# A change to a kernel

A Trainium2 kernel in Tile for eight cores. Each change is traced through the code before it is run; then its result is given, and at the end why.

## The inputs

From the reference program:

~~~python
D_MODEL = 1024
BATCH = 1
SEQ = 1024
DEPTH = 1
EPS = 1e-6
DN_HEADS = 8
DN_DK = 128
DN_DV = 128
DN_QK_WIDTH = DN_HEADS * DN_DK
DN_WIDTH = DN_HEADS * DN_DV
CONV_K = 4
CHUNK = 64
DIL_CONFIGS = ((128, 1), (512, 4), (2048, 16))
HEADS_PER_GROUP = 4
ATTN_HEADS = HEADS_PER_GROUP * len(DIL_CONFIGS)
ATTN_HEAD_DIM = 64
ATTN_WIDTH = ATTN_HEADS * ATTN_HEAD_DIM
ATTN_BLOCK = 128
IN_SPLITS = (DN_QK_WIDTH, DN_QK_WIDTH, DN_WIDTH, DN_WIDTH, DN_HEADS, DN_HEADS,
             ATTN_WIDTH, ATTN_WIDTH, ATTN_WIDTH, ATTN_WIDTH, D_MODEL, D_MODEL)
N_IN = sum(IN_SPLITS)
kernel_name = "hybrid_gated_deltanet_dilated_attn_block"
_drawn_inputs = setup_float32
def setup_float32(seed: int = 0) -> dict:
    key = jax.random.key(0)
    ks = jax.random.split(key, 16)
    f32 = jnp.float32
    d = D_MODEL
    x = jax.random.normal(ks[0], (BATCH, SEQ, d), f32)
    c = jax.random.normal(ks[1], (BATCH, d), f32)
    norm_w = 1.0 + 0.02 * jax.random.normal(ks[2], (DEPTH, d), f32)
    ada_w = jax.random.normal(ks[3], (DEPTH, d, 3 * d), f32) * d ** -0.5
    ada_b = 0.01 * jax.random.normal(ks[4], (DEPTH, 3 * d), f32)
    w_in = jax.random.normal(ks[5], (DEPTH, d, N_IN), f32) * d ** -0.5
    conv_w = jax.random.normal(ks[6], (DEPTH, CONV_K, 2 * DN_QK_WIDTH + DN_WIDTH), f32) * CONV_K ** -0.5
    a_log = jnp.log(jax.random.uniform(ks[7], (DEPTH, DN_HEADS), f32, 1.0, 16.0))
    dt = jnp.exp(jax.random.uniform(ks[8], (DEPTH, DN_HEADS), f32, np.log(1e-3), np.log(1e-1)))
    dt_bias = dt + jnp.log(-jnp.expm1(-dt))
    dn_norm_w = 1.0 + 0.02 * jax.random.normal(ks[9], (DEPTH, DN_DV), f32)
    w_proj_a = jax.random.normal(ks[10], (DEPTH, DN_WIDTH, d), f32) * DN_WIDTH ** -0.5
    w_proj_b = jax.random.normal(ks[11], (DEPTH, ATTN_WIDTH, d), f32) * ATTN_WIDTH ** -0.5
    w_out = jax.random.normal(ks[12], (DEPTH, d, d), f32) * d ** -0.5
    final_norm_w = 1.0 + 0.02 * jax.random.normal(ks[13], (d,), f32)
    return {"x": x, "c": c, "norm_w": norm_w, "ada_w": ada_w, "ada_b": ada_b, "w_in": w_in,
            "conv_w": conv_w, "a_log": a_log, "dt_bias": dt_bias, "dn_norm_w": dn_norm_w,
            "w_proj_a": w_proj_a, "w_proj_b": w_proj_b, "w_out": w_out, "final_norm_w": final_norm_w}
def setup_float32(seed=0):
    import zlib
    import numpy as np
    out = dict(_drawn_inputs(seed))
    spreads = {}
    factors = {'norm_w': 6.119, 'ada_b': 7.57, 'dn_norm_w': 22.413, 'final_norm_w': 7.445}
    for name, (base, spread) in spreads.items():
        noise = np.random.default_rng([zlib.crc32(name.encode()), seed]).standard_normal(out[name].shape)
        drawn = base * np.exp(spread * noise) if base else spread * noise
        out[name] = __import__('jax').numpy.asarray(drawn.astype(out[name].dtype))
    for name, factor in factors.items():
        out[name] = (out[name] * factor).astype(out[name].dtype)
    return out
def setup_inputs():
    return {k: jnp.asarray(v).astype(jnp.bfloat16) for k, v in setup_float32(0).items()}
~~~

## The kernel

This version passes the check below.

~~~python
import numpy as np
import ml_dtypes
from concourse import mybir, bass
from concourse.libnrt import PhysicalAddress
from concourse.replica_groups import get_dma_mask_from_physical, logical_to_physical_core_id
bf = mybir.dt.bfloat16
f32 = mybir.dt.float32
AF = mybir.ActivationFunctionType
OP = mybir.AluOpType
X = mybir.AxisListType.X
CORES = ("core_a", "core_b", "hbm")
GROUPS = [list(range(8))]
NEG = -1.0e30
def input_shard_spec():
    return {"ada_w": (None, None, CORES), "ada_b": (None, CORES)}
def _constants():
    s = np.arange(128)[:, None]
    i = np.arange(128)[None, :]
    eye = (s == i)
    le = (s <= i)
    gt = (s > i)
    def sib(m):
        return (s // m == i // m) & (s % m < m // 2) & (i % m >= m // 2)
    blocks = [eye, le, gt, -1.0 * gt, s // 2 == i // 2, np.ones((128, 128))] + [sib(m) for m in (16, 32, 64, 128)]
    blocks += [(sib(m).T)[:, np.arange(128) % m < m // 2] for m in (4, 8)]
    cst = np.concatenate([b.astype(np.float32) for b in blocks], axis=1)
    same = (s % 4) == (i % 4)
    low = i <= s
    up = i >= s
    am = [np.where(m, 0.0, NEG) for m in (up, low, same, same & low)]
    cst = np.concatenate([cst] + am, axis=1).astype(ml_dtypes.bfloat16)
    perm = [(s == 64 * h + i // 2) & (i % 2 == r) for h in range(2) for r in range(2)]
    perm += [(s // 2 == i % 64) & (i // 64 == h) & (s % 2 == r) for r in range(2) for h in range(2)]
    cst = np.concatenate([cst] + perm, axis=1).astype(ml_dtypes.bfloat16)
    x = np.arange(384)[None, :]
    per = []
    for p in range(2):
        d = 2 * s + p + 128 - x
        per.append(np.where((d >= 0) & (d <= 128), 0.0, NEG))
    per = np.concatenate(per, axis=0).astype(ml_dtypes.bfloat16)
    sel = np.concatenate([s < 64, s >= 64], axis=0).astype(np.float32)
    return cst, per, sel
def to_rank0(arm):
    r = arm.logical % 8
    base = arm.logical - r
    dst = logical_to_physical_core_id(base, 0)
    masks = [get_dma_mask_from_physical(logical_to_physical_core_id(base + q, 0), dst) for q in range(8)]
    return r, PhysicalAddress.from_phys(dst), masks
def kernel(tc, ins, outs):
    nc = tc.nc
    out = outs[0]
    V, A, G, T = nc.vector, nc.scalar, nc.gpsimd, nc.tensor
    pid = nc.partition_id()
    cst_np, per_np, sel_np = _constants()
    cst_d = nc.inline_tensor(cst_np, name="cst_tab")
    per_d = nc.inline_tensor(per_np, name="per_tab")
    sel_d = nc.inline_tensor(sel_np, name="sel_tab")
    par = pid % 2
    jh = pid // 2
    w_in = ins["w_in"]
    from contextlib import ExitStack
    with ExitStack() as es:
        P = es.enter_context(tc.sbuf_pool(name="sb", bufs=1))
        PSD = es.enter_context(tc.psum_pool(name="psd", bufs=3))
        PSF = es.enter_context(tc.psum_pool(name="psf", bufs=2))
        PA = es.enter_context(tc.psum_pool(name="pa", bufs=3))
        share = {"rhsb": "ada", "Mn": "wdn1", "MT": "raw1", "MoT5": "dgx", "AT": "ksq", "Qe": "Yf0", "Sst": "wdn1",
                 "osq": "raw1", "ozw": "MoT2", "rst": "MoT3", "yT": "dgx", "glI": "wdn0", "qd": "wdn2", "aT": "raw0", "qsq": "raw2",
                 "t1": "wdn2", "pxs": "Yf3", "mgT": "wdn0", "xf": "UW", "ybn": "dcw", "xown": "wdn3", "z2": "Yf2"}
        def sb(shape, dt, name):
            return P.tile(shape, dt, name=name, tag=share.get(name, name))
        def psd(shape=(128, 512), dt=f32):
            return PSD.tile(list(shape), dt, name="pd", tag="pd")
        def psf(shape=(128, 512), dt=f32):
            return PSF.tile(list(shape), dt, name="pf", tag="pf")
        def pa(shape=(128, 512), dt=f32):
            return PA.tile(list(shape), dt, name="pa_", tag="pa_")
        def dma(out_, in_):
            nc.sync.dma_start(out=out_, in_=in_)
        A.preload_act_table(AF.Silu)
        crow = sb([8, 128], bf, "crow")
        dma(crow[:], ins["c"][0, :].rearrange("(k p) -> k p", p=128))
        idt = sb([128, 128], bf, "idt")
        dma(idt[:], cst_d[:, 0:128])
        ada = sb([128, 8, 384], bf, "ada")
        sm = sb([11, 128], bf, "sm")
        smc = sb([13, 128], bf, "smc")
        xx = [sb([128, 4, 1024], bf, f"xx{i}") for i in range(2)]
        def xt(r):
            return xx[r // 4][:, r % 4, :]
        def xload(*rs):
            for r in rs:
                dma(xt(r), ins["x"][0, r * 128:(r + 1) * 128, :])
        xload(0, 1, 2)
        dma(sm[0:3, :], ins["ada_b"][0, :].rearrange("(k p) -> k p", p=128))
        for q in range(2):
            dma(ada[:, 4 * q:4 * q + 4, :], ins["ada_w"][0, 512 * q:512 * q + 512, :].rearrange("(k p) n -> p k n", p=128))
        dma(sm[3:11, :], ins["norm_w"][0, :].rearrange("(k p) -> k p", p=128))
        xload(3)
        for n, o in enumerate((0, 1024, 2048)):
            dma(smc[4 * n:4 + 4 * n, :], ins["conv_w"][0, :, bass.ds(pid * 128 + o, 128)])
        dma(smc[12:13, :], ins["dn_norm_w"][0:1, :])
        xload(4, 5)
        pt = psd((128, 8), bf)
        T.transpose(pt[:], crow[:], idt[0:8, 0:8])
        sc = sb([128, 8], bf, "sc")
        start = ExitStack()
        start.enter_context(tc.manual_schedule(engines={mybir.EngineType.Activation, mybir.EngineType.DVE}))
        silu_c = A.activation(sc[:], pt[:], AF.Silu)
        A.preload_act_table_set("natural_log_exp_and_others")
        eps = sb([128, 2], f32, "eps")
        V.memset(eps[:, 0:1], 1e-6)
        V.memset(eps[:, 1:2], 4 * 0.016384e-6)
        ssx = sb([128, 8], f32, "ssx")
        rsx = sb([128, 8], f32, "rsx")
        def stat(r, eng):
            jk = P.tile([128, 1024], bf, name="jk", tag="pT", bufs=3)
            if eng is A:
                A.activation(jk[:], xt(r), AF.Square, accum_out=ssx[:, r:r + 1])
            else:
                V.scalar_tensor_tensor(jk[:], in0=xt(r), scalar=1.0, in1=xt(r), op0=OP.mult, op1=OP.mult, accum_out=ssx[:, r:r + 1])
        stat(0, A)
        stat(1, V)
        stat(2, A)
        pt = psd((128, 11), bf)
        T.transpose(pt[:], sm[:], idt[0:11, 0:11])
        tm = sb([128, 11], f32, "tm")
        V.tensor_copy(tm[:], pt[:])
        nw = tm[:, 3:11]
        pm = psd()
        for k in range(8):
            for b in range(3):
                lastM = T.matmul(pm[:, 4 * k + b:4 * k + b + 1], lhsT=ada[:, k, b * 128:(b + 1) * 128], rhs=sc[:, k:k + 1], start=True, stop=True)
        warm = pa()
        with tc.issue_after(lastM.ins):
            for _ in range(25):
                T.matmul(warm[:, 0:128], lhsT=idt[:], rhs=idt[:], start=True, stop=True)
        mmine = sb([128, 3], f32, "mmine")
        V.tensor_reduce(mmine[:], pm[:, 0:32].rearrange("p (k b) -> p b k", b=4)[:, 0:3, :], op=OP.add, axis=X)
        V.tensor_tensor(mmine[:], mmine[:], tm[:, 0:3], op=OP.add)
        mod = sb([128, 8, 3], f32, "mod")
        with tc.collective(replica_groups=GROUPS, shared_outs=[mod[:]], sems=1) as cc:
            inc = cc.remote_dma_broadcast_einops(mod[:], mmine[:], remote_sem=cc.sems[0], repeat="R p f -> S p R f")
            cc.wait_inc(cc.sems[0], inc, acquire=[mod[:]])
        V.tensor_copy(xx[1][:, 2:4, 0:3], mmine[:].unsqueeze(1).to_broadcast([128, 2, 3]))
        xload(6, 7)
        wdn = [sb([128, 8, 128], bf, f"wdn{i}") for i in range(4)]
        def wslice(tl, off):
            dma(tl, w_in[0, :, bass.ds(off, tl.shape[-1])].rearrange("(k p) n -> p k n", p=128))
        wslice(wdn[1][:], pid * 128 + 1024)
        wba = sb([128, 8, 2], bf, "wba")
        wslice(wba[:, :, 0:1], pid + 4096)
        wslice(wba[:, :, 1:2], pid + 4104)
        wat = sb([128, 8, 6, 128], bf, "wat")
        QO, KO, VO, ZO = 4112, 4880, 5648, 6416
        order = [(QO, 1), (QO, 2), (QO, 0), (ZO, 0), (ZO, 1), (ZO, 2), (KO, 1), (KO, 2), (VO, 1), (VO, 2), (KO, 0), (VO, 0)]
        jodd = jh % 2
        swap = {2: ZO - QO, 3: QO - ZO, 10: VO - KO, 11: KO - VO}
        def wat_load(n):
            o, g = order[n]
            off = jh * 64 + (o + g * 256)
            if n in swap:
                off = off + jodd * swap[n]
            wslice(wat[:, :, n // 2, (n % 2) * 64:(n % 2) * 64 + 64], off)
        wat_load(10)
        wat_load(11)
        alog = sb([128, 2], bf, "alog")
        dma(alog[:, 0:1], ins["a_log"][0, bass.ds(pid, 1)].partition_broadcast(128))
        dma(alog[:, 1:2], ins["dt_bias"][0, bass.ds(pid, 1)].partition_broadcast(128))
        cst = sb([128, 23 * 128], bf, "cst")
        dma(cst[:], cst_d[:, :])
        def C(n):
            return cst[:, n * 128:(n + 1) * 128]
        ident, tri_le, gt, ngt, bd2, ones = idt[:], C(1), C(2), C(3), C(4), C(5)
        sibm = [None, None, C(6), C(7), C(8), C(9)]
        half = [cst[:, 1280:1344], cst[:, 1344:1408]]
        am12 = cst[:, 11 * 128:15 * 128]
        perm = cst[:, 15 * 128:23 * 128].rearrange("p (k x y n) -> p k x y n", k=2, x=2, y=2)
        wslice(wdn[2][:], pid * 128 + 2048)
        for n in (0, 1, 6, 7, 2, 3):
            wat_load(n)
        pmask = sb([128, 384], bf, "pmask")
        dma(pmask[:], per_d[bass.ds(par * 128, 128), :])
        q0sel = sb([128, 1], f32, "q0sel")
        dma(q0sel[:], sel_d[bass.ds(jodd * 128, 128), :])
        for n in (8, 9, 4, 5):
            wat_load(n)
        wslice(wdn[3][:], pid * 128 + 3072)
        wslice(wdn[0][:], pid * 128)
        wgg = sb([128, 2, 8, 128], bf, "wgg")
        wslice(wgg[:, 0], pid * 128 + 7184)
        wslice(wgg[:, 1], pid * 128 + 8208)
        wpa = sb([128, 8, 1024], bf, "wpa")
        wbA = sb([128, 4, 1024], bf, "wbA")
        wbB = sb([128, 2, 1024], bf, "wbB")
        wpb = ins["w_proj_b"]
        for q in range(4):
            dma(wpa[:, 2 * q:2 * q + 2, :], ins["w_proj_a"][0, 256 * q:256 * q + 256, :].rearrange("(k p) n -> p k n", p=128))
        dma(wbA[0:64, :, :], wpb[0, 256:512, :].rearrange("(j d) n -> d j n", d=64))
        dma(wbA[64:128, :, :], wpb[0, 512:768, :].rearrange("(j d) n -> d j n", d=64))
        wpb0 = wpb[0, 0:256, :].rearrange("(j o d) n -> d o j n", o=2, d=64)
        dma(wbB[64:128, :, :], wpb0[:, 0])
        dma(wbB[0:64, :, :], wpb0[:, 1])
        pba, pk, pg = pa(), pa(), pa()
        raw = [sb([128, 1027], bf, f"raw{n}") for n in range(3)]
        for n in range(3):
            G.memset(raw[n][:, 0:3], 0.0)
        def rawp(n, ps, h):
            pt = ps()
            for k in range(8):
                T.matmul(pt[:], lhsT=wdn[n][:, k, :], rhs=hT[:, k, 512 * h:512 * h + 512], start=(k == 0), stop=(k == 7))
            A.copy(raw[n][:, 3 + 512 * h:3 + 512 * h + 512], pt[:])
        def kraw(pt, h, ks):
            for k in ks:
                T.matmul(pt[:], lhsT=wdn[1][:, k, :], rhs=hT[:, k, 512 * h:512 * h + 512], start=(k == 0), stop=(k == 7))
        def pba_row(r):
            for k in range(8):
                T.matmul(pba[:, 2 * r:2 * r + 2], lhsT=hT[:, k, r * 128:(r + 1) * 128], rhs=wba[:, k, :], start=(k == 0), stop=(k == 7))
        def keep_warm(n):
            for _ in range(n):
                T.matmul(pg[:, 128:256], lhsT=idt[:], rhs=idt[:], start=True, stop=True)
        hT = sb([128, 8, 1024], bf, "hT")
        dgx = sb([128, 8, 128], bf, "dgx")
        modf = mod[:].rearrange("p a b -> p (a b)")
        s1 = sb([128, 8], f32, "s1")
        shiftc = modf[:, 0:8]
        def rstd(r):
            sl = slice(r, r + 4)
            A.activation(rsx[:, sl], ssx[:, sl], AF.Ln, scale=1.0 / 1024, bias=eps[:, 0:1])
            A.activation(rsx[:, sl], rsx[:, sl], AF.Exp, scale=-0.5)
        def diag(r):
            for u in range(r, r + 4):
                d_ = V.tensor_scalar(dgx[:, u, :], ident, rsx[:, u:u + 1], None, op0=OP.mult)
            return d_
        def turn(h, k):
            pt = psf() if k in (3, 4) or (h, k) == (1, 7) else psd()
            for q in range(4):
                r = 4 * h + q
                T.matmul(pt[:, q * 128:(q + 1) * 128], lhsT=xt(r)[:, k * 128:(k + 1) * 128], rhs=dgx[:, r, :], start=True, stop=True)
            if h == 0:
                keep_warm(3)
            if k % 2 == 0:
                return A.activation(hT[:, k, 512 * h:512 * h + 512], pt[:], AF.Identity, scale=s1[:, k:k + 1], bias=shiftc[:, k:k + 1])
            else:
                return V.tensor_scalar(hT[:, k, 512 * h:512 * h + 512], pt[:], s1[:, k:k + 1], shiftc[:, k:k + 1], op0=OP.mult, op1=OP.add)
        stat(3, A)
        stat(4, V)
        rstd(0)
        diag(0)
        V.scalar_tensor_tensor(s1[:], in0=modf[:, 8:16], scalar=1.0, in1=nw, op0=OP.add, op1=OP.mult)
        stat(5, A)
        start2 = ExitStack()
        start2.enter_context(tc.manual_schedule(engines={mybir.EngineType.PE}))
        turn(0, 0)
        turn(0, 1)
        turn(0, 2)
        turn(0, 3)
        stat(6, A)
        stat(7, V)
        pt = psf((128, 13), bf)
        T.transpose(pt[:], smc[:], idt[0:13, 0:13])
        tmc = sb([128, 13], f32, "tmc")
        V.tensor_copy(tmc[:], pt[:])
        turn(0, 4)
        turn(0, 5)
        rstd(4)
        diag(4)
        turn(0, 6)
        turn(0, 7)
        for k in range(5):
            turn(1, k)
        pba_row(0)
        pba_row(1)
        pt0 = psd()
        lastV = turn(1, 5)
        kraw(pt0, 0, range(4))
        lastA = turn(1, 6)
        kraw(pt0, 0, range(4, 8))
        lastV = turn(1, 7)
        A.copy(raw[1][:, 3:515], pt0[:])
        for r in range(2, 8):
            pba_row(r)
        pt1 = psd()
        kraw(pt1, 1, range(8))
        start2.close()
        start.close()
        A.copy(raw[1][:, 515:1027], pt1[:])
        dnw = tmc[:, 12:13]
        dcw = sb([128, 2, 4, 128], bf, "dcw")
        for n in (1, 2):
            for j in range(4):
                G.tensor_tensor(dcw[:, n - 1, j, :], ident, tmc[:, 4 * n + j:4 * n + j + 1].to_broadcast([128, 128]), op=OP.mult)
        act = sb([128, 3, 1024], bf, "act")
        ba = sb([128, 8, 2], f32, "ba")
        V.tensor_copy(ba[:].rearrange("p a b -> p (a b)"), pba[:, 0:16])
        ea = sb([128, 1], f32, "ea")
        dtb = sb([128, 1], f32, "dtb")
        with tc.issue_after(lastV.ins), tc.issue_after(lastA.ins):
            A.activation(ea[:], alog[:, 0:1], AF.Exp)
            V.tensor_scalar(ea[:], ea[:], -1.0, None, op0=OP.mult)
            V.tensor_copy(dtb[:], alog[:, 1:2])
        y = sb([128, 8], f32, "y")
        ay = sb([128, 8], f32, "ay")
        V.tensor_scalar(y[:], ba[:, :, 1], dtb[:], None, op0=OP.add)
        V.scalar_tensor_tensor(ay[:], in0=y[:], scalar=-1.0, in1=y[:], op0=OP.mult, op1=OP.max)
        A.activation(ay[:], ay[:], AF.Exp, scale=-1.0)
        ln1 = A.activation(ay[:], ay[:], AF.Ln, bias=1.0)
        V.scalar_tensor_tensor(y[:], in0=y[:], scalar=0.0, in1=ay[:], op0=OP.max, op1=OP.add)
        V.tensor_scalar(y[:], y[:], ea[:], None, op0=OP.mult)
        gh = sb([128, 2, 8], bf, "gh")
        V.tensor_copy(gh[:, 0, :], y[:])
        V.tensor_tensor(gh[:, 1, :], y[:], gh[:, 0, :], op=OP.subtract)
        beta = sb([128, 8], f32, "beta")
        A.activation(beta[:], ba[:, :, 0], AF.Exp, scale=-1.0)
        V.tensor_scalar(beta[:], beta[:], 1.0, None, op0=OP.add)
        V.reciprocal(beta[:], beta[:])
        es3 = ExitStack()
        es3.enter_context(tc.issue_after(ln1.ins))
        def bc_in(ap):
            return ap.unsqueeze(1).to_broadcast([128, 8, 128])
        def bc_col(ap):
            return ap.unsqueeze(2).to_broadcast([128, 8, 128])
        def c8(t):
            return t[:].rearrange("p (c i) -> p c i", c=8)
        def hs(t, h):
            return t[:, 4 * h:4 * h + 4, :]
        def f2(t):
            return t.rearrange("p a b -> p (a b)")
        def t8(name):
            return sb([128, 8, 128], bf, name)
        def gated(out_, pt, p0=0, p1=128):
            th = P.tile([128, 512], f32, name="th", tag="th", bufs=2)
            t = A.activation(th[p0:p1, :], pt[p0:p1, :], AF.Tanh, scale=0.5)
            V.scalar_tensor_tensor(out_, in0=th[p0:p1, :], scalar=1.0, in1=pt[p0:p1, :], op0=OP.add, op1=OP.mult)
            return t
        def proj(n, ps):
            res_ = []
            for h in range(2):
                if n != 1:
                    rawp(n, ps, h)
                pt = ps()
                for j in range(4):
                    T.matmul(pt[:], lhsT=dcw[:, n - 1, j, :], rhs=raw[n][:, 512 * h + j:512 * h + j + 512], start=(j == 0), stop=(j == 3))
                res_.append(gated(act[:, n, 512 * h:512 * h + 512], pt))
            return res_
        tanhs = proj(1, psd)
        kv0 = sb([128, 1024], bf, "kv0")
        pt = psf()
        for k in range(8):
            T.matmul(pt[:], lhsT=wat[:, k, 5, :], rhs=hT[:, k, bass.ds(par * 512, 512)], start=(k == 0), stop=(k == 7))
        kvh = sb([128, 512], bf, "kvh")
        A.copy(kvh[:], pt[:])
        kva = sb([128, 8, 512], bf, "kva")
        with tc.collective(replica_groups=GROUPS, shared_outs=[kva[:]], sems=1) as cc:
            inc = cc.remote_dma_broadcast_einops(kva[:], kvh[:], remote_sem=cc.sems[0], repeat="R p f -> S p R f")
            cc.wait_inc(cc.sems[0], inc, acquire=[kva[:]])
        qT, kT, vT = act[:, 0, :], act[:, 1, :], act[:, 2, :]
        xa = P.tile([128, 4, 8, 128], bf, name="dk0", tag="xx0")
        xb = P.tile([128, 4, 8, 128], bf, name="dk1", tag="xx1")
        Ag, Xi, Em, ET = xa[:, 0], xa[:, 1], xa[:, 2], xa[:, 3]
        GB, glI, XT, MnI = xb[:, 0], xb[:, 1], xb[:, 2], xb[:, 3]
        V.tensor_tensor(Ag, bc_in(tri_le), bc_col(gh[:, 0, :]), op=OP.mult)
        for n, m in enumerate((tri_le, gt, ones)):
            for i in range(2):
                T.matmul(pg[:, n * 8:n * 8 + 8], lhsT=m, rhs=gh[:, i, :], start=(i == 0), stop=(i == 1))
        eg = sb([128, 3, 8], f32, "eg")
        A.activation(eg[:].rearrange("p a b -> p (a b)"), pg[:, 0:24], AF.Exp)
        for h in range(2):
            pt = psd()
            for q in range(4):
                T.matmul(pt[:, q * 128:(q + 1) * 128], lhsT=Ag[:, 4 * h + q, :], rhs=gt, start=True, stop=True)
            A.activation(f2(hs(Em, h)), pt[:], AF.Exp)
            V.tensor_tensor(hs(Em, h), hs(Em, h), ngt.unsqueeze(1).to_broadcast([128, 4, 128]), op=OP.mult)
        ksq = sb([128, 1024], bf, "ksq")
        for h in range(2):
            V.tensor_tensor(ksq[:, 512 * h:512 * h + 512], kT[:, 512 * h:512 * h + 512], kT[:, 512 * h:512 * h + 512], op=OP.mult)
        for c in range(8):
            T.matmul(pk[:, c:c + 1], lhsT=ksq[:, c * 128:(c + 1) * 128], rhs=ones[:, 0:1], start=True, stop=True)
        kn = sb([128, 8], f32, "kn")
        rk = sb([128, 8], f32, "rk")
        rk2 = sb([128, 8], f32, "rk2")
        nt = sb([128, 8], f32, "nt")
        i32 = mybir.dt.int32
        V.tensor_scalar(kn[:], pk[:, 0:8], 4e-6, None, op0=OP.add)
        V.reciprocal(rk2[:], kn[:])
        brk2 = sb([128, 8], f32, "brk2")
        bG = sb([128, 8], f32, "bG")
        rbv = sb([128, 8], f32, "rbv")
        V.tensor_tensor(brk2[:], beta[:], rk2[:], op=OP.mult)
        def mm8(dst_fn, groups):
            for h in range(2):
                pt = psd()
                for q in range(4):
                    c = 4 * h + q
                    for n, (l, r) in enumerate(groups):
                        T.matmul(pt[:, q * 128:(q + 1) * 128], lhsT=l[:, c, :], rhs=r[:, c, :], start=(n == 0), stop=(n == len(groups) - 1))
                dst_fn(h, pt[:].rearrange("p (a b) -> p a b", a=4))
        knT8 = kT.rearrange("p (c i) -> p c i", c=8)
        qT8 = qT.rearrange("p (c i) -> p c i", c=8)
        Yf = []
        for l in range(6):
            Yf.append(t8(f"Yf{l}"))
            G.memset(f2(Yf[l][:]).bitcast(mybir.dt.uint32), 0)
        Mn = t8("Mn")
        def scaled(h, p_):
            for q in range(4):
                c = 4 * h + q
                V.scalar_tensor_tensor(Mn[:, c, :], in0=p_[:, q, :], scalar=brk2[:, c:c + 1], in1=Em[:, c, :], op0=OP.mult, op1=OP.mult)
        mm8(scaled, [(knT8, knT8)])
        for h in range(2):
            V.tensor_tensor(hs(MnI, h), hs(Mn, h), ident.unsqueeze(1).to_broadcast([128, 4, 128]), op=OP.add)
        pt = psd((128, 1024), bf)
        for c in range(8):
            T.transpose(pt[:, c * 128:(c + 1) * 128], MnI[:, c, :], ident)
        V.tensor_tensor(Xi, MnI, bc_in(bd2), op=OP.mult)
        MT = t8("MT")
        for h in range(2):
            A.copy(hs(MT, h), hs(c8(pt), h))
        V.tensor_tensor(XT, c8(pt), bc_in(bd2), op=OP.mult)
        MoT = [MT, MT]
        for l in range(2, 6):
            m = t8(f"MoT{l}")
            G.tensor_tensor(m[:], MT[:], bc_in(sibm[l]), op=OP.mult)
            MoT.append(m)
        def lo(t, m):
            return t.rearrange("p c (b h) -> p c b h", h=m)[:, :, :, 0:m // 2]
        def hi(t, m):
            return t.rearrange("p c (b h) -> p c b h", h=m)[:, :, :, m // 2:m]
        for l in range(6):
            m = 4 << l
            def mmh(lt, rt):
                pt = psd()
                for c in range(8):
                    T.matmul(pt[:, c * 64:(c + 1) * 64].rearrange("p (b h) -> p b h", h=m // 2), lhsT=lt[:, c, :], rhs=rt[:, c], start=True, stop=True)
                return pt[:].rearrange("p (c b h) -> p c b h", c=8, h=m // 2)
            Y = lo(Yf[l][:], m)
            p_ = mmh(MoT[l], lo(Xi, m))
            if l < 2:
                V.tensor_tensor(Y, p_, half[l].rearrange("p (b h) -> p b h", h=m // 2).unsqueeze(1).to_broadcast([128, 8, 128 // m, m // 2]), op=OP.mult)
            else:
                A.copy(Y, p_)
            pu = mmh(XT, Y) if l < 5 else None
            pv = mmh(Yf[l], hi(XT, m))
            if l < 5:
                V.tensor_tensor(lo(Xi, m), pu, lo(Xi, m), op=OP.add)
            V.tensor_tensor(hi(XT, m), pv, hi(XT, m), op=OP.add)
        V.tensor_tensor(bG[:], brk2[:], eg[:, 0, :], op=OP.mult)
        def newton(r, v, t, steps):
            V.tensor_scalar(r.bitcast(i32), v.bitcast(i32), -0.5, 1597463007.0, op0=OP.mult, op1=OP.add)
            for _ in range(steps):
                V.scalar_tensor_tensor(t, in0=r, scalar=-0.5, in1=r, op0=OP.mult, op1=OP.mult)
                V.tensor_tensor(t, t, v, op=OP.mult)
                V.scalar_tensor_tensor(r, in0=t, scalar=1.5, in1=r, op0=OP.add, op1=OP.mult)
        newton(rk[:], kn[:], nt[:], 3)
        V.scalar_tensor_tensor(rbv[:], in0=beta[:], scalar=0.5, in1=rk[:], op0=OP.mult, op1=OP.mult)
        G.tensor_tensor(glI, bc_in(ident), bc_col(eg[:, 2, :]), op=OP.mult)
        tanhs += proj(2, psf)
        hTp = hT[:].rearrange("p k (u two) -> p k u two", two=2)
        q1z = sb([128, 512], bf, "q1z")
        q2z = sb([128, 512], bf, "q2z")
        q0z = sb([128, 512], bf, "q0z")
        G.memset(q1z[64:128, :], 0.0)
        G.memset(q2z[0:64, :], 0.0)
        zsB = sb([128, 512], bf, "zsB")
        zsA = sb([128, 512], bf, "zsA")
        k12 = sb([128, 512], bf, "k12")
        v12 = sb([128, 512], bf, "v12")
        def aproj(n):
            pt = psf()
            for k in range(8):
                T.matmul(pt[:], lhsT=wat[:, k, n, :], rhs=hTp[:, k, :, bass.ds(par, 1)].rearrange("p u o -> p (u o)"), start=(k == 0), stop=(k == 7))
            return pt
        pt = aproj(0)
        V.tensor_copy(q1z[0:64, :], pt[0:64, :])
        A.copy(q2z[64:128, :], pt[64:128, :])
        pt = aproj(3)
        A.copy(k12[:], pt[:])
        V.tensor_copy(kv0[:].rearrange("p (a b) -> p a b", a=2), kva[:, bass.ds(jh * 2, 2), :])
        pt = aproj(1)
        A.activation(q0z[:], pt[:], AF.Copy, scale=q0sel[:])
        tanhs.append(gated(zsB[:], pt))
        qc = P.tile([128, 2, 1024], f32, name="qc", tag="kva")
        for h in range(2):
            rawp(0, psf, h)
        for j in range(4):
            G.tensor_tensor(qc[:, min(j, 1), :], raw[0][:, j:j + 1024], tmc[:, j:j + 1].to_broadcast([128, 1024]), op=OP.mult)
            if j:
                G.tensor_tensor(qc[:, 0, :], qc[:, 0, :], qc[:, 1, :], op=OP.add)
        rhsb = sb([128, 8, 256], bf, "rhsb")
        kdec = sb([128, 8, 128], bf, "kdec")
        pt = pa((128, 1024), bf)
        for c in range(8):
            T.transpose(pt[:, c * 128:(c + 1) * 128], kT[:, c * 128:(c + 1) * 128], ident)
        for h in range(2):
            hc = slice(4 * h, 4 * h + 4)
            V.tensor_tensor(rhsb[:, hc, 128:256], hs(c8(pt), h), bG[:, hc].unsqueeze(2).to_broadcast([128, 4, 128]), op=OP.mult)
        for c in range(8):
            A.activation(kdec[:, c, :], pt[:, c * 128:(c + 1) * 128], AF.Copy, scale=eg[:, 1, c:c + 1])
        pt = pa((128, 1024), bf)
        for c in range(8):
            T.transpose(pt[:, c * 128:(c + 1) * 128], vT[:, c * 128:(c + 1) * 128], ident)
        V.tensor_tensor(rhsb[:, 0:4, 0:128], hs(c8(pt), 0), rbv[:, 0:4].unsqueeze(2).to_broadcast([128, 4, 128]), op=OP.mult)
        for c in range(4, 8):
            A.activation(rhsb[:, c, 0:128], pt[:, c * 128:(c + 1) * 128], AF.Copy, scale=rbv[:, c:c + 1])
        UW = sb([128, 8, 256], bf, "UW")
        for c in range(0, 8, 2):
            pt = psd()
            for q in range(2):
                T.matmul(pt[:, q * 256:(q + 1) * 256], lhsT=XT[:, c + q, :], rhs=rhsb[:, c + q, :], start=True, stop=True)
            e = A.copy if (c // 2) % 2 else V.tensor_copy
            e(UW[:, c:c + 2, :], pt[:].rearrange("p (a b) -> p a b", a=2))
        U, W = UW[:, :, 0:128], UW[:, :, 128:256]
        AT = t8("AT")
        mm8(lambda h, p_: V.tensor_tensor(hs(AT, h), hs(glI, h), p_, op=OP.subtract), [(W, kdec)])
        Sst = t8("Sst")
        V.memset(Sst[:, 0, :], 0.0)
        for c in range(7):
            pt = psd()
            T.matmul(pt[:, 0:128], lhsT=kdec[:, c, :], rhs=U[:, c, :], start=True, stop=(c == 0))
            if c:
                T.matmul(pt[:, 0:128], lhsT=AT[:, c, :], rhs=Sst[:, c, :], start=False, stop=True)
            V.tensor_copy(Sst[:, c + 1, :], pt[:, 0:128])
        vk = sb([128, 12, 128], bf, "vk")
        k12p = k12[:].rearrange("p (b i r) -> p b i r", b=2, r=2)
        ybo = sb([128, 8, 2, 64], bf, "ybo")
        ybu = ybo[:].rearrange("p s g (i r) -> p g s i r", r=2)
        zAu = zsA[:].rearrange("p (s i r) -> p s i r", s=8, r=2)
        pe = sb([128, 2944], bf, "pe")
        md = sb([128, 8, 2], f32, "md")
        units = []
        off = 0
        for blk in range(4):
            w = 256 if blk == 0 else 384
            k0 = 256 * blk + 256 - w
            segs = [(0, w, q0z[:, blk * 128:blk * 128 + 128], kv0[:, k0:k0 + w], pmask[:, 384 - w:384])]
            units.append((off, w, segs))
            off += w
        for b in range(2):
            for rho in range(2):
                q1, q2 = [t[:].rearrange("p (b i r) -> p b i r", b=2, r=2)[:, b, :, rho] for t in (q1z, q2z)]
                ks = [k12p[:, n, :, rho] for n in range(2)]
                if b == 0:
                    segs = [(0, 128, q1, ks[0], am12[:, 128:256]), (128, 128, q2, ks[0], am12[:, 384:512])]
                else:
                    segs = [(n * 128, 128, (q1, q1, q2, q2)[n], ks[n % 2], am12[:, n * 128:n * 128 + 128]) for n in range(4)]
                units.append((off, 128 * len(segs), segs))
                off += 128 * len(segs)
        for n in (4, 5, 6, 7, 0, 1, 2, 3):
            off, w, segs = units[n]
            sp_ = pa()
            for (o, sw, q_, r_, m_) in segs:
                T.matmul(sp_[:, o:o + sw], lhsT=ident, rhs=m_, start=True, stop=False)
                T.matmul(sp_[:, o:o + sw], lhsT=q_, rhs=r_, start=False, stop=True)
            V.reduce_max(md[:, n, 0:1], sp_[:, 0:w], axis=X)
            V.tensor_scalar(md[:, n, 0:1], md[:, n, 0:1], -0.125, None, op0=OP.mult)
            A.activation(pe[:, off:off + w], sp_[:, 0:w], AF.Exp, scale=0.125, bias=md[:, n, 0:1], accum_out=md[:, n, 1:2])
        pt = aproj(4)
        A.copy(v12[:], pt[:])
        pt = aproj(2)
        tanhs.append(gated(zsA[:], pt))
        z2 = sb([128, 8, 128], bf, "z2")
        for h in range(2):
            pt = psf()
            for k in range(8):
                T.matmul(pt[:], lhsT=wdn[3][:, k, :], rhs=hT[:, k, 512 * h:512 * h + 512], start=(k == 0), stop=(k == 7))
            tanhs.append(gated(f2(hs(z2, h)), pt))
        dnw2 = sb([128, 1], f32, "dnw2")
        V.tensor_scalar(dnw2[:], dnw, 0.5 * float(np.sqrt(128.0)), None, op0=OP.mult)
        v12p = v12[:].rearrange("p (b i r) -> p b i r", b=2, r=2)
        pt = pa((128, 1024), bf)
        for rho in range(2):
            for b in range(2):
                n = rho * 2 + b
                T.transpose(pt[:, n * 128:(n + 1) * 128], v12p[:, b, :, rho], ident)
        V.tensor_copy(vk[:, 0:4, :], pt[:, 0:512].rearrange("p (a b) -> p a b", a=4))
        pt = pa((128, 1024), bf)
        for n in range(8):
            T.transpose(pt[:, n * 128:(n + 1) * 128], kv0[:, n * 128:(n + 1) * 128], ident)
        vk_last = V.tensor_copy(vk[:, 4:12, :], c8(pt))
        hl = sb([128, 2, 2, 2, 2, 2], bf, "hl")
        oth = sb([128, 2, 8], f32, "oth")
        md5 = md[:].rearrange("p (k u) c -> p k (u c)", k=2)
        hl3 = hl[:].rearrange("p k h b x c -> p k h (b x c)")
        V.tensor_copy(hl3[:, :, 0, :], md5)
        V.tensor_tensor(hl3[:, :, 1, :], md5, hl3[:, :, 0, :], op=OP.subtract)
        pc_ = pa()
        pc = pc_[:, 0:32].rearrange("p (k h b x c) -> p k h b x c", k=2, h=2, b=2, x=2)
        for kind in range(2):
            for x in range(2):
                for y_ in range(2):
                    T.matmul(pc[:, kind, :, :, x, :], lhsT=perm[:, kind, x, y_, :], rhs=hl[:, 1 - kind, :, :, y_, :], start=(y_ == 0), stop=(y_ == 1))
        pch = pc_[:, 0:32].rearrange("p (k h n) -> p k h n", k=2, h=2)
        V.tensor_copy(oth[:], pch[:, :, 0, :])
        V.tensor_tensor(oth[:], oth[:], pch[:, :, 1, :], op=OP.add)
        mo = md[:].rearrange("p u c -> p c u")
        ot = oth[:].rearrange("p k (u c) -> p c (k u)", c=2)
        wx = sb([128, 4, 8], f32, "wx")
        V.tensor_tensor(wx[:, 2, :], mo[:, 0, :], ot[:, 0, :], op=OP.min)
        V.tensor_tensor(wx[:, 0, :], wx[:, 2, :], mo[:, 0, :], op=OP.subtract)
        V.tensor_tensor(wx[:, 1, :], wx[:, 2, :], ot[:, 0, :], op=OP.subtract)
        A.activation(wx[:, 0:2, :], wx[:, 0:2, :], AF.Exp)
        V.tensor_tensor(wx[:, 2, :], wx[:, 0, :], mo[:, 1, :], op=OP.mult)
        V.tensor_tensor(wx[:, 3, :], wx[:, 1, :], ot[:, 1, :], op=OP.mult)
        V.tensor_tensor(wx[:, 2, :], wx[:, 2, :], wx[:, 3, :], op=OP.add)
        V.reciprocal(wx[:, 2, :], wx[:, 2, :])
        V.tensor_tensor(wx[:, 3, :], wx[:, 0, :], wx[:, 2, :], op=OP.mult)
        with tc.issue_after(vk_last.ins):
            for h in range(2):
                tanhs.append(gated(act[:, 0, 512 * h:512 * h + 512], qc[:, 0, 512 * h:512 * h + 512]))
        for h in range(2):
            pt = psd()
            T.matmul(pt[:], lhsT=gt, rhs=f2(hs(Ag, h)), start=True, stop=True)
            A.activation(f2(hs(ET, h)), pt[:], AF.Exp)
            pt = psd()
            T.matmul(pt[:], lhsT=ones, rhs=f2(hs(Ag, h)), start=True, stop=True)
            A.activation(f2(hs(GB, h)), pt[:], AF.Exp)
        V.tensor_tensor(ET, ET, bc_in(tri_le), op=OP.mult)
        aT = t8("aT")
        mm8(lambda h, p_: V.tensor_tensor(hs(aT, h), p_, hs(ET, h), op=OP.mult), [(knT8, qT8)])
        qd = t8("qd")
        V.tensor_tensor(qd[:], qT8, GB, op=OP.mult)
        qsq = t8("qsq")
        A.activation(f2(qsq[:]), qT, AF.Square, scale=0.128)
        Qe = t8("Qe")
        mm8(lambda h, p_: V.tensor_tensor(hs(Qe, h), hs(qd, h), p_, op=OP.subtract), [(W, aT)])
        on = sb([128, 8], f32, "on")
        orr = sb([128, 8], f32, "orr")
        ont = sb([128, 8], f32, "ont")
        osq, ozw, rst, yT = t8("osq"), t8("ozw"), t8("rst"), t8("yT")
        for h in range(2):
            pt = psd()
            for q in range(4):
                c = 4 * h + q
                T.matmul(pt[:, q * 128:(q + 1) * 128], lhsT=U[:, c, :], rhs=aT[:, c, :], start=True, stop=(c == 0))
                if c:
                    T.matmul(pt[:, q * 128:(q + 1) * 128], lhsT=Sst[:, c, :], rhs=Qe[:, c, :], start=False, stop=True)
            p3 = pt[:].rearrange("p (a b) -> p a b", a=4)
            A.activation(hs(osq, h), p3, AF.Square)
            V.scalar_tensor_tensor(hs(ozw, h), in0=p3, scalar=dnw2[:], in1=hs(z2, h), op0=OP.mult, op1=OP.mult)
        pt = psd()
        for c in range(8):
            T.matmul(pt[:, c:c + 1], lhsT=qsq[:, c, :], rhs=ones[:, 0:1], start=True, stop=False)
            T.matmul(pt[:, c:c + 1], lhsT=osq[:, c, :], rhs=ones[:, 0:1], start=False, stop=True)
        V.tensor_scalar(on[:], pt[:, 0:8], 4 * 0.016384e-6, None, op0=OP.add)
        newton(orr[:], on[:], ont[:], 2)
        for h in range(2):
            V.tensor_tensor(hs(rst, h), ident.unsqueeze(1).to_broadcast([128, 4, 128]), orr[:, 4 * h:4 * h + 4].unsqueeze(2).to_broadcast([128, 4, 128]), op=OP.mult)
            pt = psd()
            T.matmul(pt[:], lhsT=ones, rhs=f2(hs(rst, h)), start=True, stop=True)
            V.tensor_tensor(hs(yT, h), pt[:].rearrange("p (a b) -> p a b", a=4), hs(ozw, h), op=OP.mult)
        for n, (off, w, segs) in enumerate(units):
            dz = P.tile([128, 128], bf, name="dz", tag="dz", bufs=4)
            G.tensor_tensor(dz[:], ident, wx[:, 3, n:n + 1].to_broadcast([128, 128]), op=OP.mult)
            pT = P.tile([128, 4, 128], bf, name="pT", tag="pT", bufs=3)
            nblk = w // 128
            pt = pa()
            for q in range(nblk):
                T.matmul(pt[:, q * 128:(q + 1) * 128], lhsT=pe[:, off + q * 128:off + (q + 1) * 128], rhs=dz[:], start=True, stop=True)
            e = A.copy if n % 2 else V.tensor_copy
            e(pT[:, 0:nblk, :], pt[:, 0:nblk * 128].rearrange("p (a b) -> p a b", a=nblk))
            po = pa() if nblk == 4 else pt[:, 512 - 128 * (1 if n < 4 else 2):512]
            if n < 4:
                for q in range(nblk):
                    T.matmul(po[:, 0:128], lhsT=vk[:, 4 + 2 * n + 2 - nblk + q, :], rhs=pT[:, q, :], start=(q == 0), stop=(q == nblk - 1))
                V.scalar_tensor_tensor(ybo[:, 2 * n:2 * n + 2, 1, :], in0=po[:, 0:128].rearrange("p (s i) -> p s i", s=2), scalar=0.5, in1=zsB[:, n * 128:n * 128 + 128].rearrange("p (s i) -> p s i", s=2), op0=OP.mult, op1=OP.mult)
                continue
            b, rho = (n - 4) // 2, n % 2
            for g in range(2):
                for q in range(nblk // 2):
                    T.matmul(po[:, g * 128:(g + 1) * 128], lhsT=vk[:, rho * 2 + q, :], rhs=pT[:, g * (nblk // 2) + q, :], start=(q == 0), stop=(q == nblk // 2 - 1))
                ps_ = slice(64 * g, 64 * g + 64)
                V.scalar_tensor_tensor(ybu[ps_, 0, 4 * b:4 * b + 4, :, rho], in0=po[ps_, g * 128:(g + 1) * 128].rearrange("p (s i) -> p s i", s=4), scalar=0.5, in1=zAu[ps_, 4 * b:4 * b + 4, :, rho], op0=OP.mult, op1=OP.mult)
        ybr = sb([128, 8, 128], bf, "ybr")
        with tc.collective(replica_groups=GROUPS, shared_outs=[ybr[:]], sems=1) as cc:
            inc = cc.remote_dma_broadcast_einops(ybr[:], ybo[:].rearrange("p s g i -> p s (g i)"), remote_sem=cc.sems[0], rearrange="R P S F -> S P R F")
            cc.wait_inc(cc.sems[0], inc, acquire=[ybr[:]])
        sga = [None, None]
        for g in (1, 0):
            sgm = P.tile([128, 8, 128], bf, name=f"sgm{g}", tag=f"sgm{g}")
            for h in range(2):
                pt = psf()
                for k in range(8):
                    T.matmul(pt[:], lhsT=wgg[:, g, k, :], rhs=hT[:, k, 512 * h:512 * h + 512], start=(k == 0), stop=(k == 7))
                tanhs.append(A.activation(f2(hs(sgm, h)), pt[:], AF.Tanh, scale=0.5))
            sga[g] = P.tile([128, 8, 128], bf, name=f"sga{g}", tag=f"sga{g}")
            with tc.collective(replica_groups=GROUPS, shared_outs=[sga[g][:]], sems=1) as cc:
                inc = cc.remote_dma_broadcast_einops(sga[g][:], sgm[:], remote_sem=cc.sems[0], rearrange="R P S F -> S P R F")
                cc.wait_inc(cc.sems[0], inc, acquire=[sga[g][:]])
        yall = t8("yall")
        with tc.collective(replica_groups=GROUPS, shared_outs=[yall[:]], sems=1) as cc:
            inc = cc.remote_dma_broadcast_einops(yall[:], yT[:], remote_sem=cc.sems[0], rearrange="R P S F -> S P R F")
            cc.wait_inc(cc.sems[0], inc, acquire=[yall[:]])
        es3.close()
        woa = P.tile([128, 6, 1024], bf, name="woa", tag="wat")
        wob = sb([128, 2, 1024], bf, "wob")
        for q in range(3):
            dma(woa[:, 2 * q:2 * q + 2, :], ins["w_out"][0, 256 * q:256 * q + 256, :].rearrange("(k p) n -> p k n", p=128))
        dma(wob[:], ins["w_out"][0, 768:1024, :].rearrange("(k p) n -> p k n", p=128))
        def wo(k):
            return woa[:, k, :] if k < 6 else wob[:, k - 6, :]
        xown = sb([128, 1024], bf, "xown")
        dma(xown[:], ins["x"][0, bass.ds(pid * 128, 128), :])
        fnw = sb([128, 1024], bf, "fnw")
        dma(fnw[:], ins["final_norm_w"][:].partition_broadcast(128))
        ybr4 = ybr[:].rearrange("p (j two) (g i) -> p j two g i", two=2, g=2)
        t1, t2, mgT = t8("t1"), t8("t2"), t8("mgT")
        ybn = sb([128, 2, 64, 2], bf, "ybn")
        for j in range(4):
            hp = slice(0, 64) if j % 2 else slice(64, 128)
            A.copy(ybn[hp, j // 2], ybr4[hp, j, :, 1, :].rearrange("p two i -> p i two"))
        def yb(j):
            return ybr4[:, j, :, 0, :].rearrange("p two i -> p i two") if j < 4 else ybn[:, j - 4]
        def wb(j, n):
            return (wbA[:, j] if j < 4 else wbB[:, j - 4])[:, n * 128:n * 128 + 128]
        for h in range(2):
            pt = psd()
            for q in range(4):
                n = 4 * h + q
                for j in range(6):
                    T.matmul(pt[:, q * 128:(q + 1) * 128].rearrange("p (i r) -> p i r", r=2), lhsT=wb(j, n), rhs=yb(j), start=(j == 0), stop=(j == 5))
            V.scalar_tensor_tensor(hs(t2, h), in0=sga[1][:, 4 * h:4 * h + 4, :], scalar=1.0, in1=pt[:].rearrange("p (a b) -> p a b", a=4), op0=OP.add, op1=OP.mult)
        tail = ExitStack()
        pre = ExitStack()
        for i_ in tanhs:
            pre.enter_context(tc.issue_after(i_.ins))
        A.preload_act_table_set("natural_log_exp_and_others")
        pre.close()
        tail.enter_context(tc.manual_schedule(engines={mybir.EngineType.Activation, mybir.EngineType.DVE}))
        for h in range(2):
            pt = psf()
            for q in range(4):
                n = 4 * h + q
                for k in range(8):
                    T.matmul(pt[:, q * 128:(q + 1) * 128], lhsT=wpa[:, k, n * 128:n * 128 + 128], rhs=yall[:, k, :], start=(k == 0), stop=(k == 7))
            V.scalar_tensor_tensor(hs(t1, h), in0=sga[0][:, 4 * h:4 * h + 4, :], scalar=1.0, in1=pt[:].rearrange("p (a b) -> p a b", a=4), op0=OP.add, op1=OP.mult)
            V.tensor_tensor(hs(mgT, h), hs(t1, h), hs(t2, h), op=OP.add)
        px = [[pa() for _ in range(2)]]
        px.append([pa(), psf()])
        def half64(t, u):
            return t[:, :, 64 * u:64 * u + 64]
        def blocks64(pt):
            return pt[:].rearrange("p (a b) -> p a b", a=8)
        for u in range(2):
            for h in range(2):
                T.matmul(px[u][h][64 * u:64 * u + 64, :], lhsT=ident[:, 64 * u:64 * u + 64], rhs=xown[:, 512 * h:512 * h + 512], start=True, stop=False)
        pxs = t8("pxs")
        hgate = sb([128, 8], f32, "hgate")
        V.tensor_scalar(hgate[:], modf[:, 16:24], 0.5, None, op0=OP.mult)
        def pxt(u, pt, ns):
            for n in ns:
                for k in range(8):
                    T.matmul(pt[:, n * 64:n * 64 + 64], lhsT=wo(k)[:, n * 128:n * 128 + 128], rhs=half64(mgT, u)[:, k, :], start=(k == 0), stop=(k == 7))
        def pxt_out(u, pt):
            V.tensor_tensor(half64(pxs, u), blocks64(pt), hgate[:].unsqueeze(2).to_broadcast([128, 8, 64]), op=OP.mult)
        pxt0, pxt1 = psd(), psd()
        pxt(0, pxt0, range(8))
        pxt_out(0, pxt0)
        pxt(1, pxt1, range(4))
        xf = sb([128, 1024], f32, "xf")
        ss = sb([128, 4], f32, "ss")
        res = [[P.tile([128, 512], bf, name=f"res{u}{h}", tag=f"res{u}{h}") for h in range(2)] for u in range(2)]
        ev = [P.tile([128, 8, 512], bf, name=f"ev{i}", tag=f"xx{i}") for i in range(2)]
        for i in range(2):
            for r in range(8):
                G.memset(ev[i][:, r, :].bitcast(mybir.dt.uint32), 0)
        for u in range(2):
            rows = slice(64 * u, 64 * u + 64)
            for n in range(8):
                T.matmul(px[u][n // 4][rows, (n % 4) * 128:(n % 4) * 128 + 128], lhsT=half64(pxs, u)[:, n, :], rhs=ident, start=False, stop=(n % 4 == 3))
            jk2 = P.tile([128, 1024], bf, name="jk2", tag="th", bufs=2)
            for h in range(2):
                sl = slice(512 * h, 512 * h + 512)
                A.activation(jk2[rows, sl], px[u][h][rows, :], AF.Square, accum_out=ss[rows, 2 * h:2 * h + 1])
                V.tensor_tensor(xf[rows, sl], px[u][h][rows, :], fnw[rows, sl], op=OP.mult)
                if h == 0:
                    V.tensor_scalar(ss[rows, 1:2], ss[rows, 0:1], 1.0 / 1024, 1e-6, op0=OP.mult, op1=OP.add)
            if u == 0:
                pxt(1, pxt1, range(4, 8))
                pxt_out(1, pxt1)
            A.activation(ss[rows, 2:3], ss[rows, 2:3], AF.Ln, scale=1.0 / 1024, bias=ss[rows, 1:2])
            A.activation(ss[rows, 2:3], ss[rows, 2:3], AF.Exp, scale=-0.5)
            V.tensor_scalar(res[u][0][rows, :], xf[rows, 0:512], ss[rows, 2:3], None, op0=OP.mult)
            A.activation(res[u][1][rows, :], xf[rows, 512:1024], AF.Copy, scale=ss[rows, 2:3])
        tail.close()
        pieces = [(u, h, slice(64 * u, 64 * u + 64)) for u in range(2) for h in range(2)]
        with tc.collective(replica_groups=GROUPS, shared_outs=[ev[0][:], ev[1][:]], sems=4) as cc:
            for arm in tc.SwitchCoreId(engines=[mybir.EngineType.Pool], n=128):
                r, d, masks = to_rank0(arm)
                if r == 0:
                    cc.wait_entry_barrier(synchronizes=[ev[0][:], ev[1][:]])
                for i, (u, h, rows) in enumerate(pieces):
                    if r:
                        cc.remote_dma(ev[h][rows, r, :], res[u][h][rows, :], remote_sem=cc.sems[i], pid=d.pnc, routing_id=d.rid, dma_engine_mask=masks[r])
            for i, (u, h, rows) in enumerate(pieces):
                for arm in tc.SwitchCoreId(engines=[mybir.EngineType.Pool], n=128):
                    r, d, masks = to_rank0(arm)
                    if r == 0:
                        cc.wait_inc(cc.sems[i], sum(bin(m).count("1") for m in masks[1:]), acquire=[ev[h][rows, :, :]])
        own = out[0, 0:1024, :].rearrange("(r p) n -> p r n", p=128)
        with tc.manual_schedule(engines={mybir.EngineType.SP}):
            for u in range(2):
                for u_, h, rows in pieces[2 * u:2 * u + 2]:
                    dma(out[0, rows, 512 * h:512 * h + 512], res[u][h][rows, :])
                for u_, h, rows in pieces[2 * u:2 * u + 2]:
                    dma(own[rows, 1:8, 512 * h:512 * h + 512], ev[h][rows, 1:8, :])
~~~

## The check

Each version is built for the chip and then run in the instruction-level simulator with its race detector on. The run must end, and the outputs must be finite and agree with the reference within bounds. A version can fail by a data race, a semaphore race, a deadlock, NaN or inf, wrong values, a read of memory that it has not written, or a refusal by the build. The simulator fills memory that was never written with NaN and refuses most reads of bytes that still belong to an earlier tile. Tile gives a tile its slot at its first write; tiles of one tag take their slots in the order in which the code first writes them, while other ready work may be reordered; a deadlock over slots is found when the kernel is built.

## Change 1, to the kernel above

~~~diff
--- before.py
+++ after.py
@@ -650,7 +650,7 @@
             V.tensor_tensor(hs(yT, h), pt[:].rearrange("p (a b) -> p a b", a=4), hs(ozw, h), op=OP.mult)
         for n, (off, w, segs) in enumerate(units):
             dz = P.tile([128, 128], bf, name="dz", tag="dz", bufs=4)
-            G.tensor_tensor(dz[:], ident, wx[:, 3, n:n + 1].to_broadcast([128, 128]), op=OP.mult)
+            dz_last = G.tensor_tensor(dz[:], ident, wx[:, 3, n:n + 1].to_broadcast([128, 128]), op=OP.mult)
             pT = P.tile([128, 4, 128], bf, name="pT", tag="pT", bufs=3)
             nblk = w // 128
             pt = pa()
@@ -670,10 +670,6 @@
                     T.matmul(po[:, g * 128:(g + 1) * 128], lhsT=vk[:, rho * 2 + q, :], rhs=pT[:, g * (nblk // 2) + q, :], start=(q == 0), stop=(q == nblk // 2 - 1))
                 ps_ = slice(64 * g, 64 * g + 64)
                 V.scalar_tensor_tensor(ybu[ps_, 0, 4 * b:4 * b + 4, :, rho], in0=po[ps_, g * 128:(g + 1) * 128].rearrange("p (s i) -> p s i", s=4), scalar=0.5, in1=zAu[ps_, 4 * b:4 * b + 4, :, rho], op0=OP.mult, op1=OP.mult)
-        ybr = sb([128, 8, 128], bf, "ybr")
-        with tc.collective(replica_groups=GROUPS, shared_outs=[ybr[:]], sems=1) as cc:
-            inc = cc.remote_dma_broadcast_einops(ybr[:], ybo[:].rearrange("p s g i -> p s (g i)"), remote_sem=cc.sems[0], rearrange="R P S F -> S P R F")
-            cc.wait_inc(cc.sems[0], inc, acquire=[ybr[:]])
         sga = [None, None]
         for g in (1, 0):
             sgm = P.tile([128, 8, 128], bf, name=f"sgm{g}", tag=f"sgm{g}")
@@ -690,6 +686,10 @@
         with tc.collective(replica_groups=GROUPS, shared_outs=[yall[:]], sems=1) as cc:
             inc = cc.remote_dma_broadcast_einops(yall[:], yT[:], remote_sem=cc.sems[0], rearrange="R P S F -> S P R F")
             cc.wait_inc(cc.sems[0], inc, acquire=[yall[:]])
+        ybr = sb([128, 8, 128], bf, "ybr")
+        with tc.collective(replica_groups=GROUPS, shared_outs=[ybr[:]], sems=1) as cc:
+            inc = cc.remote_dma_broadcast_einops(ybr[:], ybo[:].rearrange("p s g i -> p s (g i)"), remote_sem=cc.sems[0], rearrange="R P S F -> S P R F")
+            cc.wait_inc(cc.sems[0], inc, acquire=[ybr[:]])
         es3.close()
         woa = P.tile([128, 6, 1024], bf, name="woa", tag="wat")
         wob = sb([128, 2, 1024], bf, "wob")
@@ -712,6 +712,20 @@
             return ybr4[:, j, :, 0, :].rearrange("p two i -> p i two") if j < 4 else ybn[:, j - 4]
         def wb(j, n):
             return (wbA[:, j] if j < 4 else wbB[:, j - 4])[:, n * 128:n * 128 + 128]
+        pre = ExitStack()
+        tail = ExitStack()
+        for i_ in tanhs:
+            pre.enter_context(tc.issue_after(i_.ins))
+        A.preload_act_table_set("natural_log_exp_and_others")
+        pre.close()
+        tail.enter_context(tc.manual_schedule(engines={mybir.EngineType.Activation, mybir.EngineType.DVE}))
+        for h in range(2):
+            pt = psf()
+            for q in range(4):
+                n = 4 * h + q
+                for k in range(8):
+                    T.matmul(pt[:, q * 128:(q + 1) * 128], lhsT=wpa[:, k, n * 128:n * 128 + 128], rhs=yall[:, k, :], start=(k == 0), stop=(k == 7))
+            V.scalar_tensor_tensor(hs(t1, h), in0=sga[0][:, 4 * h:4 * h + 4, :], scalar=1.0, in1=pt[:].rearrange("p (a b) -> p a b", a=4), op0=OP.add, op1=OP.mult)
         for h in range(2):
             pt = psd()
             for q in range(4):
@@ -719,20 +733,6 @@
                 for j in range(6):
                     T.matmul(pt[:, q * 128:(q + 1) * 128].rearrange("p (i r) -> p i r", r=2), lhsT=wb(j, n), rhs=yb(j), start=(j == 0), stop=(j == 5))
             V.scalar_tensor_tensor(hs(t2, h), in0=sga[1][:, 4 * h:4 * h + 4, :], scalar=1.0, in1=pt[:].rearrange("p (a b) -> p a b", a=4), op0=OP.add, op1=OP.mult)
-        tail = ExitStack()
-        pre = ExitStack()
-        for i_ in tanhs:
-            pre.enter_context(tc.issue_after(i_.ins))
-        A.preload_act_table_set("natural_log_exp_and_others")
-        pre.close()
-        tail.enter_context(tc.manual_schedule(engines={mybir.EngineType.Activation, mybir.EngineType.DVE}))
-        for h in range(2):
-            pt = psf()
-            for q in range(4):
-                n = 4 * h + q
-                for k in range(8):
-                    T.matmul(pt[:, q * 128:(q + 1) * 128], lhsT=wpa[:, k, n * 128:n * 128 + 128], rhs=yall[:, k, :], start=(k == 0), stop=(k == 7))
-            V.scalar_tensor_tensor(hs(t1, h), in0=sga[0][:, 4 * h:4 * h + 4, :], scalar=1.0, in1=pt[:].rearrange("p (a b) -> p a b", a=4), op0=OP.add, op1=OP.mult)
             V.tensor_tensor(hs(mgT, h), hs(t1, h), hs(t2, h), op=OP.add)
         px = [[pa() for _ in range(2)]]
         px.append([pa(), psf()])
@@ -760,9 +760,10 @@
         ss = sb([128, 4], f32, "ss")
         res = [[P.tile([128, 512], bf, name=f"res{u}{h}", tag=f"res{u}{h}") for h in range(2)] for u in range(2)]
         ev = [P.tile([128, 8, 512], bf, name=f"ev{i}", tag=f"xx{i}") for i in range(2)]
-        for i in range(2):
-            for r in range(8):
-                G.memset(ev[i][:, r, :].bitcast(mybir.dt.uint32), 0)
+        with tc.issue_after(dz_last.ins):
+            for i in range(2):
+                for r in range(8):
+                    G.memset(ev[i][:, r, :], 0.0)
         for u in range(2):
             rows = slice(64 * u, 64 * u + 64)
             for n in range(8):
~~~

### Trace

1. The hunks in order.
   - `dz_last = G.tensor_tensor(dz[:], ...)` names the last diagonal build; no operand changes.
   - The `ybr` collective is removed from before the gate loop and re-added after the `yall` collective, before `es3.close()`. Buffers: `ybr`, `ybo`, one semaphore.
   - `pre`, `tail`, the table preload, the manual schedule and the `wpa` loop (psf, `t1`) move ahead of the `wb` loop (psd, `t2`). The `mgT` add now ends the `wb` loop.
   - The `ev` memsets lose `.bitcast(mybir.dt.uint32)`, write 0.0 as bf16, and sit under `tc.issue_after(dz_last.ins)`.

2. `dz_last`: the loop runs n = 0..7, so the name holds the n = 7 instruction on Pool. The memsets are on Pool too, the engine on which `issue_after` adds edges. Could the edge close a cycle? The n = 7 `dz` needs `wx`, and the `dz` slot of n = 3 (bufs=4), which the n = 3 matmuls release. None of these reads `ev`. `ev` has tags `xx0` and `xx1`, previously `xa` and `xb`, whose last readers are the ET/GB/glI/XT uses; all precede the tail in data flow. No cycle.

3. The memset operand: `ev[i][:, r, :]` is bf16 [128, 512], value 0.0, on GpSimd into SBUF. `G.memset(raw[n][:, 0:3], 0.0)` has the same dtype and form. Same bytes, 1024 per partition per r, all eight r. The collective still lists `ev[0][:], ev[1][:]` in `shared_outs`, so remote writes follow the zeroing. Legal and ordered.

4. The collective order: formerly ybr, sga1, sga0, yall; now sga1, sga0, yall, ybr. Could the peers disagree? Every core runs one program and each collective takes its own `sems=1`, so the order is the same on all eight. Does a new wait cycle form? The send of `ybr` needs `ybo`, written by the units loop; `yall` needs `yT`, written before that loop. Neither reads `ybr`. The wait for `ybr` gates `ybn` and the `wb` matmuls. No circular dependence.

5. Slots around the moved collective: `ybr` has its own tag, bufs=1, one tile, so moving its first write changes no slot order. `sga`, `sgm` and `yall` are likewise single-tile tags. `ybn` shares `dcw`, whose readers are the `proj` matmuls, long done. The copies to `ybn` still come after the collective and read `ybr4`.

6. First-write order for shared tags in the moved loops. `t1` shares `wdn2`, with `qd` between; order in the tag: wdn2, qd, t1. `mgT` shares `wdn0` with glI's name unused by `sb` (`glI` is a view of `xb`). `t2` has its own tag. Swapping the first writes of `t1` and `t2` reorders no tag. `qd` was last read in the `Qe` subtraction, before `yT`, so `t1` can take the slot.

7. The manual schedule fixes Activation and DVE in code order from `tail.enter_context`. Now the DVE order is t1(0), t1(1), t2(0), mgT(0), t2(1), mgT(1). t1 needs psf and `yall`, `sga[0]`; t2 needs psd, `ybr`, `sga[1]`. The `ybn` copies on Activation precede the manual region in code; do any ACT instructions inside it wait on something behind them? The first is the `Square` on `px[u][h]`, after `pxs`. The copies could be scheduled freely before; they do not depend on anything in the region, so no cycle arises.

8. PSUM slots: psf bufs=2. The wpa loop writes two psf tiles, drained by t1(0), t1(1), the first DVE instructions of the region; then `psf()` for `px[1][1]` takes a released slot. psd bufs=3: two wb tiles drained by t2(0), t2(1), then `pxt0`, `pxt1`. When t1(1) waits for its matmul, does that matmul wait on a psd drain? It uses psf, with the gate tiles freed by the tanh activations, which `pre` keeps ahead of the preload. No cycle.

9. `mgT` halves: `hs(mgT, h)` reads `hs(t1, h)`, written by the earlier loop for both h, and `hs(t2, h)`, written one line before. All eight blocks are covered before `pxt`. Values equal the former sum.

10. The preload: with `tanhs` complete (gates appended before), the load still follows every Tanh. Activations after it are Square, Ln, Exp and Copy, plus the `ybn` copies, which any set serves; the Trainium skill states that cheap functions such as copy are in every set.

11. Forecast: a pass. The riskiest new access is t2(0) on DVE behind t1(1) while `ybr` arrives last; `cc.wait_inc(cc.sems[0], inc, acquire=[ybr[:]])` and the separate psd/psf pools close it.

Verdict before the run: it passes the check (chance of passing: 88 in 100).

### Result

The version passed the check.

## Why change 1 passed

A near version read memory that it had not written, or went out of bounds:

~~~text
concourse.bass_interp.WorkerFailure: Worker process crashed during simulation: 2 (exit code 1), 5 (exit code 1), 7 (exit code 1), 8 (exit code 1)
Worker 2 raised RuntimeError: Attempt to read data for sbuf tensor ev0_1756 (id: 165) accessed memory that's potentially conflicting with
- dk0_581 (line 358, id: 63)
(The other workers' errors are in this exception's `raised`, and on stderr.)
~~~

From that version to this one:

~~~diff
--- before.py
+++ after.py
@@ -651,5 +651,5 @@
         for n, (off, w, segs) in enumerate(units):
             dz = P.tile([128, 128], bf, name="dz", tag="dz", bufs=4)
-            G.tensor_tensor(dz[:], ident, wx[:, 3, n:n + 1].to_broadcast([128, 128]), op=OP.mult)
+            dz_last = G.tensor_tensor(dz[:], ident, wx[:, 3, n:n + 1].to_broadcast([128, 128]), op=OP.mult)
             pT = P.tile([128, 4, 128], bf, name="pT", tag="pT", bufs=3)
             nblk = w // 128
@@ -761,4 +761,8 @@
         res = [[P.tile([128, 512], bf, name=f"res{u}{h}", tag=f"res{u}{h}") for h in range(2)] for u in range(2)]
         ev = [P.tile([128, 8, 512], bf, name=f"ev{i}", tag=f"xx{i}") for i in range(2)]
+        with tc.issue_after(dz_last.ins):
+            for i in range(2):
+                for r in range(8):
+                    G.memset(ev[i][:, r, :], 0.0)
         for u in range(2):
             rows = slice(64 * u, 64 * u + 64)
~~~

The place most likely to break is the final read `dma(own[rows, 1:8, 512 * h:512 * h + 512], ev[h][rows, 1:8, :])`. It stands outside any arm, so all eight cores execute it. Blocks 1 to 7 of `ev` are filled only by `cc.remote_dma(ev[h][rows, r, :], ...)` sent to rank 0; on a core with r above 0 nothing arrives. There the local `G.memset(ev[i][:, r, :], 0.0)` is the only writer. It covers i = 0, 1 and r = 0 to 7, 512 bf16 columns each, so every byte read is written.

The near version differs by exactly these memsets and `dz_last`. Without them `ev`, tag `xx0`, still overlies `xa`, the tile named `dk0`. Worker 2 accordingly reported a read of `ev0_1756` conflicting with `dk0_581`. The message does not name the reading instruction, but the output DMA is the only one in the printed code that reads `ev`.

Dropping the bitcast leaves the same bytes zeroed, and `issue_after(dz_last.ins)` only places the memsets later on Pool. On rank 0, the collective's `shared_outs=[ev[0][:], ev[1][:]]` still keeps the arriving pieces behind the zeroing. The deciding rule, that most reads of bytes still belonging to an earlier tile are refused, is the check's, and such a refusal is seen in the message.

The trace in hindsight. Step 3 came closest: it counted "1024 per partition per r, all eight r", which is right, and tied the zeroing to the collective's `shared_outs`. It did not ask who reads `ev` on the seven other cores, where the zeroing is the sole writer; that is the need the near run exposes. Step 11 put the risk at t2(0) instead. Steps 4 to 9, on the moved `ybr` collective and the swapped products, are borne out by the simulator pass, as is the finding in step 2 that no cycle runs through `dz_last`. None of this was run on a chip.

To carry over. When a change touches the zeroing of a receive buffer that only one core receives into, check which cores read it: where every core executes the final copy, the local fill is the only write on the others.
